# A change to a kernel

A Trainium2 kernel in Tile. Each change is traced through the code before it is run; then its result is given, and at the end why.

## The inputs

From the reference program:

~~~python
D_MODEL = 1024
BATCH = 1
SEQ = 256
DEPTH = 2
GRID_W = 64
CTX_LEN = 256
N_MIXERS = 2
N_A_LAYERS = (DEPTH + N_MIXERS - 1) // N_MIXERS
N_B_LAYERS = DEPTH // N_MIXERS
DN_ALPHA = (2.0 * DEPTH) ** 0.25
DN_BETA = (8.0 * DEPTH) ** -0.25
LN_EPS = 1e-5
CHUNK = 128
ROWS_PER_CHUNK = CHUNK // GRID_W
A_WIDTH = D_MODEL
A_HEADS = 8
A_GROUP = A_WIDTH // A_HEADS
GLA_HEADS = 4
GLA_DK = D_MODEL // 2 // GLA_HEADS
GLA_DV = D_MODEL // GLA_HEADS
GLA_QK = GLA_HEADS * GLA_DK
GLA_V = GLA_HEADS * GLA_DV
GLA_GATE_RANK = 16
GLA_TAU = 16.0
GLA_CHUNK = 64
GLA_IN = 2 * GLA_QK + 2 * GLA_V + 2 * GLA_GATE_RANK
PEER_HEADS = 8
PEER_NKEYS = 128
PEER_EXPERTS = PEER_NKEYS * PEER_NKEYS
PEER_QDIM = 128
PEER_HALF = PEER_QDIM // 2
PEER_TOPK = 16
PEER_BLOCK = 128
CHUNK_2 = 64
PE_DIM = 256
EPS = 1e-6
M_HEADS = 4
M_DK = 256
M_DV = 256
M_QK = M_HEADS * M_DK
M_V = M_HEADS * M_DV
CONV_K = 4
R_HEADS = 4
R_DK = 256
R_DV = 512
R_QK = R_HEADS * R_DK
R_V = R_HEADS * R_DV
def setup_inputs(seed=0):
    out = dict(first_inputs(seed))
    for name, value in second_inputs(seed + 1).items():
        if name != "x":
            out[name + "_2"] = value
    return out
def setup_inputs(seed=0):
    import zlib
    import numpy as np
    out = dict(_drawn_inputs(seed))
    spreads = {}
    factors = {'ctx': 3.191,
     'c_ctx': 4.461,
     'b_mod': 3.118,
     'a_norm_g': 8.0,
     'a_norm_b': 8.0,
     'a_b_s': 22.276,
     'b_w_gate': 2.992,
     'b_gate_bias': 8.0,
     'b_gn_g': 36.356,
     'conv_b_2': 8.0,
     'm_norm_g_2': 3.063,
     'r_norm_g_2': 2.778,
     'b_ff2_2': 3.299,
     'norm3_g_2': 14.737}
    for name, (base, spread) in spreads.items():
        noise = np.random.default_rng([zlib.crc32(name.encode()), seed]).standard_normal(out[name].shape)
        drawn = base * np.exp(spread * noise) if base else spread * noise
        out[name] = __import__('jax').numpy.asarray(drawn.astype(out[name].dtype))
    for name, factor in factors.items():
        out[name] = (out[name] * factor).astype(out[name].dtype)
    return out
~~~

## The kernel

This version passes the check below. Parts that the changes do not touch are left out, as marked.

~~~python
from contextlib import ExitStack
import numpy as np
import concourse.bass as bass
import concourse.tile as tile
import concourse.bacc as bacc
from concourse import mybir
from concourse.bass_utils import run_bass_kernel_spmd
F = mybir.dt.float32
R = mybir.dt.float32r
F16 = mybir.dt.float16
U32 = mybir.dt.uint32
U8 = mybir.dt.uint8
AF = mybir.ActivationFunctionType
OP = mybir.AluOpType
AX = mybir.AxisListType.X
D = 1024
ALPHA = (2.0 * 2) ** 0.25
LN_EPS = 1e-5
RMS_EPS = 1e-6
PIECES = ((0, 44), (44, 42), (86, 42))
SUB = 22
NEG = -3.0e38
WSCALE = 16384.0
LOOK = 2
class Nil:
    def __getattr__(self, _):
        return self
    def __call__(self, *a, **k):
        return self
    def __getitem__(self, _):
        return self
NIL = Nil()
def drain(gen):
    for _ in gen:
        pass
def braid(main, n_main, side, n_side):
    done = 0.0
    for _ in main:
        done += n_side / max(n_main, 1)
        while done >= 1.0:
            done -= 1.0
            next(side, None)
        yield
    for _ in side:
        yield
class Body:
    def __init__(self, nc, tc, sb, ps, dram, order):
        self.nc, self.tc, self.sb, self.pp, self.dram = nc, tc, sb, ps, dram
        self.order = order
        self.dry = order is None
        self.asked = []
        self.cur = self.n_dma = self.n_split = self.live = 0
        self.raw, self.ready = {}, {}
        self.uid = 0
        self.mm, self.tr = nc.tensor.matmul, nc.tensor.transpose
        self.tick, self.due = 0, []
    def t(self, shape, dt=F, tag="", bufs=1):
        if self.dry:
            return NIL
        self.uid += 1
        return self.sb.tile(shape, dt, tag=tag, name=f"{tag}_{self.uid}", bufs=bufs)
    def p(self, shape, tag):
        if self.dry:
            return NIL
        self.uid += 1
        return self.pp.tile(shape, F, tag=tag, name=f"{tag}_{self.uid}", bufs={"acc": 4, "u": 2, "s": 2}[tag])
    def r4(self):
        return self.t([128, 1024], F, "r4", 3)
    def r2(self):
        return self.t([128, 512], F, "k2", 2)
    def r1(self):
        return self.t([128, 256], F, "k1", 6)
    def slot(self, shape, dt=F):
        return self.t(shape, dt, "H", 4)
    def act(self, out, in_, f=AF.Copy, **k):
        self.nc.scalar.activation(out, in_, f, **k)
    def row(self, name, off, n=1024, tile_=None):
        r = self.r4() if tile_ is None else tile_
        if not self.dry:
            a = self.dram[name]
            self.nc.sync.dma_start(r[:, :n], bass.AP(tensor=a.tensor, offset=a.offset + off, ap=[[0, 128], [1, n]]))
        return r
    def later(self, fn, n=1):
        if not self.dry:
            self.due.append((self.tick + n, fn))
    def settle(self, all_=True):
        while self.due and (all_ or any(t <= self.tick for t, _ in self.due)):
            now = [d for d in self.due if all_ or d[0] <= self.tick]
            self.due = [d for d in self.due if not (all_ or d[0] <= self.tick)]
            for _, fn in now:
                fn()
    def W(self, name, i, split=True):
        if self.dry:
            self.asked.append((name, i, split))
            return (NIL, NIL) if split else NIL
        assert self.order[self.cur] == (name, i, split)
        o = self.order
        while True:
            while self.n_dma < len(o) and self.live < 4:
                nm, j, _ = o[self.n_dma]
                raw = self.t([128, 1024], F, "raw", 4)
                self.nc.sync.dma_start(raw, self.dram[nm][j])
                self.raw[self.n_dma] = raw
                self.n_dma += 1
                self.live += 1
            if self.n_split < len(o) and self.n_split <= self.cur + LOOK and self.n_split < self.n_dma:
                if not o[self.n_split][2]:
                    if self.n_split > self.cur:
                        break
                    self.ready[self.n_split] = self.raw.pop(self.n_split)
                else:
                    raw = self.raw.pop(self.n_split)
                    h, l = self.t([128, 1024], R, "wh", 3), self.t([128, 1024], R, "wl", 3)
                    self.act(h, raw)
                    self.nc.vector.tensor_sub(l, raw, h.bitcast(F))
                    self.ready[self.n_split] = (h, l)
                self.live -= 1
                self.n_split += 1
                continue
            break
        self.tick += 1
        self.settle(False)
        got = self.ready.pop(self.cur)
        self.cur += 1
        return got
    def mm_b(self, ps, w, x, n=128, cols=slice(None)):
        (wh, wl), (xh, xl) = w, x
        for k in range(8):
            a, b = wh[:, k * n:(k + 1) * n], wl[:, k * n:(k + 1) * n]
            self.mm(ps, a, xh[:, k, cols], start=k == 0, stop=False)
            self.mm(ps, a, xl[:, k, cols], start=False, stop=False)
            self.mm(ps, b, xh[:, k, cols], start=False, stop=k == 7)
    def mm_a(self, ps, w, xh, xl, start, stop):
        wh, wl = w
        for t in range(2):
            a, b = xh[:, t * 128:(t + 1) * 128], xl[:, t * 128:(t + 1) * 128]
            for d in range(2):
                self.mm(ps[t][d], a, wh[:, d * 512:(d + 1) * 512], start=start, stop=False)
            for d in range(2):
                self.mm(ps[t][d], a, wl[:, d * 512:(d + 1) * 512], start=False, stop=False)
            for d in range(2):
                self.mm(ps[t][d], b, wh[:, d * 512:(d + 1) * 512], start=False, stop=stop)
    def accs(self):
        return [[self.p([128, 512], "acc") for _ in range(2)] for _ in range(2)]
    def gemm_a(self, name, first, x, kd=8, ps=None, split_x=None):
        ps = self.accs() if ps is None else ps
        for k in range(kd):
            self.mm_a(ps, self.W(name, first + k), x[0][:, k, :], x[1][:, k, :], k == 0, k == kd - 1)
            yield
        self.out = ps
    def run_a(self, *a, **k):
        drain(self.gemm_a(*a, **k))
        return self.out
    def xt(self, src, dst, scale=None, shift=None, nk=8, off=0, tag="s"):
        v = self.nc.vector
        pend = None
        for j in range(nk // 2):
            ps = self.p([128, 2, 256], tag)
            for k in range(2):
                for t in range(2):
                    self.tr(ps[:, k, t * 128:(t + 1) * 128], src(t, 2 * j + k), self.ident)
            h, l = dst[0][:, 2 * j:2 * j + 2, off:off + 256], dst[1][:, 2 * j:2 * j + 2, off:off + 256]
            if scale is None:
                y = ps
            else:
                y = self.t([128, 2, 256], F, "k2", 2)
                for k in range(2):
# ... lines 168 to 170 left out
                    else:
                        v.tensor_scalar(y[:, k], ps[:, k], s, shift(2 * j + k), op0=OP.mult, op1=OP.add)
            self.act(h, y)
            if pend is not None:
                v.tensor_sub(*pend)
            pend = (l, y, h.bitcast(F))
            yield
        v.tensor_sub(*pend)
    def xt_tiles(self):
        return self.t([128, 8, 256], R, "xth"), self.t([128, 8, 256], R, "xtl")
    def rstd(self, out, var, eps, n=1):
        self.nc.vector.tensor_scalar(out, var, eps, None, op0=OP.add)
        self.nc.gpsimd.tensor_tensor(out, out, self.mhalf if n == 1 else self.mhalf4, op=OP.pow)
    def norm(self, x, n=1024):
        v = self.nc.vector
        nb = max(1, n // 512)
        st, mv = self.t([128, 2, 6], F, "st", 2), self.t([128, 2], F, "mv", 2)
        for j in range(nb):
            v.bn_stats(st[:, j], x[:, j * (n // nb):(j + 1) * (n // nb)])
        v.bn_aggr(mv, st[:, :nb])
        r = self.t([128, 1], F, "rs", 2)
        self.rstd(r, mv[:, 1:2], LN_EPS)
        v.tensor_scalar(x, x, mv[:, 0:1], r, op0=OP.subtract, op1=OP.mult)
    def row_of(self, i, j, s):
        r = self.r4()
        for d in range(2):
            ps = self.p([128, 512], "s")
            for k in range(4):
                src = self.mT[:, i, j, 4 * d + k, s:s + 1]
                self.mm(ps[:, k * 128:(k + 1) * 128], src.to_broadcast([128, 128]), self.ident, start=True, stop=True)
            self.act(r[:, d * 512:(d + 1) * 512], ps)
        return r
    def consts(self):
        nc = self.nc
        self.cst = self.t([128, self.n_cst], F, "cst")
        self.col = self.t([128, self.n_col], F, "col")
        self.cT = self.t([128, 8, 2], F, "cT")
        nc.sync.dma_start(self.cT, self.dram["cT"])
        nc.sync.dma_start(self.cst, self.dram["cst"])
        nc.sync.dma_start(self.col, self.dram["col"])
        self.xl, self.xc = self.t([128, 2, 1024], F, "xl"), self.t([128, 2, 1024], F, "xc")
        self.ident = self.cst[:, 0:128]
        self.upper = self.cst[:, 128:256]
        self.iota = self.t([128, 128, 4], F16, "iota")
        self.rank = self.t([128, 16, 16], F16, "rank")
        if not self.dry:
            io = self.k1()
            nc.sync.dma_start(io[:, 0:128], self.dram["iota"])
            self.nc.vector.tensor_copy(self.iota, io[:, 0:128, None].to_broadcast([128, 128, 4]))
            self.nc.vector.tensor_copy(self.rank, io[:, 0:16, None].to_broadcast([128, 16, 16]))
        self.nc.scalar.activation(self.cT, self.cT, AF.Silu)
        self.mT = self.t([128, 2, 6, 8, 2], F, "mT")
        self.mhalf4 = self.t([128, 4], F, "mhalf")
        self.nc.vector.memset(self.mhalf4, -0.5)
        self.mhalf = self.mhalf4[:, 0:1]
    def c(self, name, a=0, n=None):
        o, w = COLS[name]
        n = w - a if n is None else n
        return self.col[:, o + a:o + a + n]
    def mods(self, i, j):
        ps = self.p([128, 8, 2], "s")
        for d in range(8):
            w = self.W(f"mod{i}", j * 8 + d, False)
            for k in range(8):
                self.mm(ps[:, d, :], w[:, k * 128:(k + 1) * 128], self.cT[:, k, :], start=k == 0, stop=k == 7)
            if d < 7:
                yield
        b = self.c("bmod", i * 48 + j * 8, 8)
        out = self.mT[:, i, j]
        self.nc.vector.tensor_tensor(out, ps, b[:, :, None].to_broadcast([128, 8, 2]) if not self.dry else NIL, op=OP.add)
        if j in (1, 4):
            self.nc.vector.tensor_scalar(out, out, 1.0, None, op0=OP.add)
        yield
    def fold(self, i, j, ln, s):
        f = self.t([128, 2, 8], F, "fold", 2)
        v = self.nc.vector
        sc, sh = self.mT[:, i, j + 1, :, s], self.mT[:, i, j, :, s]
        g, b = self.c("lngT", ln * 8, 8), self.c("lnbT", ln * 8, 8)
        v.tensor_mul(f[:, 0], g, sc)
        v.tensor_mul(f[:, 1], b, sc)
        v.tensor_add(f[:, 1], f[:, 1], sh)
        return (lambda k: f[:, 0, k:k + 1]), (lambda k: f[:, 1, k:k + 1])
    def affine(self, x, ln, eng):
        g, b = self.row("ln_g", ln * 1024), self.row("ln_b", ln * 1024)
        for t in range(2):
            eng.tensor_tensor(x[:, t], x[:, t], g, op=OP.mult)
            eng.tensor_tensor(x[:, t], x[:, t], b, op=OP.add)
    def resid(self, x, ps, g):
        v = self.nc.vector
        for t in range(2):
            tm = self.r4()
            for d in range(2):
                v.tensor_mul(tm[:, d * 512:(d + 1) * 512], ps[t][d], g[:, d * 512:(d + 1) * 512])
            v.scalar_tensor_tensor(x[:, t], x[:, t], ALPHA, tm, op0=OP.mult, op1=OP.add)
    def mixer0(self):
        v, nc = self.nc.vector, self.nc
        X = {0: self.xl, 1: self.xc}
        for s, n in ((1, "ctx"), (0, "x")):
            nc.sync.dma_start(X[s], self.dram[n])
        xh, xl = self.slot([128, 8, 512], R), self.slot([128, 8, 512], R)
        drain(self.mods(0, 0))
        drain(self.mods(0, 1))
        for s in (0, 1):
            drain(self.xt(lambda t, k: X[s][:, t, k * 128:(k + 1) * 128], (xh, xl),
                          lambda k: self.mT[:, 0, 1, k, s:s + 1], lambda k: self.mT[:, 0, 0, k, s:s + 1], off=256 * s))
        V, U = self.slot([128, 4, 1024]), self.slot([128, 4, 1024])
        def group(name, g, x):
            ps = [self.p([128, 512], "acc") for _ in range(4)]
            for kp in range(4):
                wh, wl = self.W(name, g * 4 + kp)
                for k in range(2):
                    a, b = wh[:, k * 512:(k + 1) * 512], wl[:, k * 512:(k + 1) * 512]
                    for t in range(4):
                        c = slice(t * 128, (t + 1) * 128)
                        first, last = kp + k == 0, kp == 3 and k == 1
                        self.mm(ps[t], x[0][:, 2 * kp + k, c], a, start=first, stop=False)
                        self.mm(ps[t], x[0][:, 2 * kp + k, c], b, start=False, stop=False)
                        self.mm(ps[t], x[1][:, 2 * kp + k, c], a, start=False, stop=last)
            return ps
        gr, br = self.row("a_g", 0), self.row("a_b", 0)
        sts = [self.t([128, 2, 6], F, f"mst{t}") for t in range(4)]
        for g in (2, 3):
            ps = group("ain", g, (xh, xl))
            for t in range(4):
                o = V[:, t, (g - 2) * 512:(g - 1) * 512]
                self.act(o, ps[t], AF.Gelu_apprx_tanh)
                v.bn_stats(sts[t][:, g - 2], o)
        for t in range(4):
            mv, r = self.t([128, 2], F, "mv", 2), self.t([128, 1], F, "rs", 2)
            v.bn_aggr(mv, sts[t])
            self.rstd(r, mv[:, 1:2], LN_EPS)
            v.tensor_scalar(V[:, t], V[:, t], mv[:, 0:1], r, op0=OP.subtract, op1=OP.mult)
            v.tensor_mul(V[:, t], V[:, t], gr)
            v.tensor_add(V[:, t], V[:, t], br)
        drain(self.mods(0, 2))
        ws = self.r4() if self.dry else self.r4().rearrange("p (h q) -> p h q", q=128)
        nc.sync.dma_start(ws, self.dram["wsT"])
        for g in (0, 1):
            ps = group("ain", g, (xh, xl))
            for t in range(4):
                self.act(U[:, t, g * 512:(g + 1) * 512], ps[t], AF.Gelu_apprx_tanh)
            for h in range(4 * g, 4 * g + 4):
                p = self.p([128, 4, 128], "u")
                self.mm(p, ws[:, h, :], V[:, :, h * 128:(h + 1) * 128], start=True, stop=True)
                u = U[:, :, h * 128:(h + 1) * 128]
                v.scalar_tensor_tensor(u, p, self.c("bsT", h, 1), u, op0=OP.add, op1=OP.mult)
        uh, ul = self.slot([128, 8, 512], R), self.slot([128, 8, 512], R)
        for s in (0, 1):
            drain(self.xt(lambda t, k: U[:, 2 * s + t, k * 128:(k + 1) * 128], (uh, ul), off=256 * s, tag="u"))
        gs = [self.row_of(0, 2, s) for s in range(2)]
        for g in (0, 1):
            ps = group("aout", g, (uh, ul))
            c = slice(g * 512, (g + 1) * 512)
            for t in (2, 3, 0, 1):
                s = t // 2
                tm = self.r2()
                v.tensor_mul(tm, ps[t], gs[s][:, c])
                x = X[s][:, t % 2, c]
                v.scalar_tensor_tensor(x, x, ALPHA, tm, op0=OP.mult, op1=OP.add)
            if g == 0:
                drain(self.mods(0, 3))
                drain(self.mods(0, 4))
    def hat_xt(self, x, fold, space=None):
        if space is None:
            xt = self.xt_tiles()
        else:
            sp = self.slot([128, 2, 8, 256], R)
            xt = (sp[:, 0], sp[:, 1])
        yield from self.xt(lambda t, k: x[:, t, k * 128:(k + 1) * 128], xt, *fold)
        self.xt_out = xt
    def routing(self, li, x):
        v, nc = self.nc.vector, self.nc
        pk = {n: self.t([128, 256], F16, "pk" + n) for n in ("i1", "i2", "wh", "wl")}
        self.pk = pk
        v16 = [self.t([128, 8, 2, 16], F, f"v16{t}") for t in range(2)]
        iu = [self.t([128, 8, 2, 16], U32, f"iu{t}") for t in range(2)]
        tv = [self.t([128, 8, 16], F, f"tv{t}") for t in range(2)]
        tp = [self.t([128, 8, 16], U32, f"tp{t}") for t in range(2)]
        keys = self.t([128, 256], F, "keys")
        nc.sync.dma_start(keys, self.dram["keys"][li])
        def top(val, idx, src, tmp):
            v.max(val[:, 0:8], src)
            v.max_index(idx[:, 0:8], val[:, 0:8], src)
            v.match_replace(tmp, val[:, 0:8], src, NEG)
            v.max(val[:, 8:16], tmp)
            v.max_index(idx[:, 8:16], val[:, 8:16], tmp)
        def pick(h, t, sc):
            if self.dry:
                return
            tmp = self.t([128, 256], F, "k1", 6)
            for s in range(2):
                top(v16[t][:, h, s], iu[t][:, h, s], sc[:, s * 128:(s + 1) * 128], tmp[:, s * 128:(s + 1) * 128])
            cand = self.t([128, 256], F, "k1", 6)
            for a, b, m, o in ((0, 4, 16, 0), (4, 16, 4, 64)):
                v.tensor_tensor(cand[:, o:o + (b - a) * m].rearrange("p (a b) -> p a b", b=m),
                                v16[t][:, h, 0, a:b, None].to_broadcast([128, b - a, m]),
                                v16[t][:, h, 1, None, 0:m].to_broadcast([128, b - a, m]), op=OP.add)
            top(tv[t][:, h], tp[t][:, h], cand[:, 0:112], tmp[:, 0:112])
        pend = None
        for h in range(8):
            ps = self.p([128, 256], "s")
            self.mm_b(ps, self.W(f"wq{li}", h), x)
            q = self.t([128, 256], F, "k1", 6)
            self.act(q, ps)
            yield
            for t in range(2):
                sc = self.p([128, 256], "s")
                self.mm(sc, q[:, t * 128:(t + 1) * 128], keys, start=True, stop=True)
                if pend is not None:
                    pick(*pend)
                pend = (h, t, sc)
                yield
        pick(*pend)
        for t in range(2):
            if self.dry:
                for _ in range(4):
                    yield
                continue
            pf = tp[t].rearrange("p a b -> p (a b)")
            f = self.t([128, 2, 128], F, "k1", 6)
            g = self.t([128, 2, 128], U32, "k1", 6)
            v.tensor_copy(f[:, 0], pf)
            v.tensor_scalar(g[:, 0], pf, 2, 2, op0=OP.logical_shift_right, op1=OP.logical_shift_left)
            v.tensor_copy(f[:, 1], g[:, 0])
            v.tensor_scalar(g[:, 0], pf, 15, None, op0=OP.bitwise_and)
            v.tensor_scalar(g[:, 1], pf, 4, None, op0=OP.logical_shift_right)
            gf = self.t([128, 2, 128], F, "k1", 6)
            v.tensor_copy(gf, g)
            m = self.t([128, 2, 128], F, "k1", 6)
            ab = self.t([128, 2, 128], F16, "k1", 6)
            v.tensor_scalar(m[:, 0], f[:, 0], 64.0, None, op0=OP.is_ge)
            v.tensor_scalar(m[:, 1], f[:, 1], 0.25, -12.0, op0=OP.mult, op1=OP.add)
            v.tensor_sub(f[:, 0], f[:, 0], f[:, 1])
            v.tensor_sub(m[:, 1], m[:, 1], gf[:, 1])
# ... lines 405 to 408 left out
            v.tensor_add(ab[:, 1], gf[:, 0], f[:, 0])
            idf = self.t([128, 2, 8, 16], F16, "k1", 6)
            v.tensor_copy(idf, iu[t].rearrange("p h s k -> p s h k"))
            yield
            I = self.t([128, 2, 128], F, "k1", 6)
            for s in range(2):
                oh = self.t([128, 8, 16, 16], F16, "r4", 3)
                av = ab[:, s].rearrange("p (h k) -> p h k", k=16)
                v.tensor_tensor(oh, av[:, :, None, :].to_broadcast([128, 8, 16, 16]),
                                self.rank[:, None, :, :].to_broadcast([128, 8, 16, 16]), op=OP.is_equal)
                v.tensor_tensor(oh, oh, idf[:, s, :, :, None].to_broadcast([128, 8, 16, 16]), op=OP.mult)
                for w in (8, 4, 2):
                    v.tensor_add(oh[:, :, 0:w], oh[:, :, 0:w], oh[:, :, w:2 * w])
                v.tensor_add(I[:, s].rearrange("p (h k) -> p h k", k=16), oh[:, :, 0], oh[:, :, 1])
                yield
            w = self.k1()[:, 0:128].rearrange("p (a b) -> p a b", b=16)
            v.tensor_tensor(w, tv[t], tv[t][:, :, 0:1].to_broadcast([128, 8, 16]), op=OP.subtract)
            self.act(w, w, AF.Exp)
            sm = self.t([128, 8], F, "sm")
            v.tensor_reduce(sm, w, axis=AX, op=OP.add)
            v.reciprocal(sm, sm)
            v.tensor_scalar(sm, sm, WSCALE, None, op0=OP.mult)
            v.tensor_tensor(w, w, sm[:, :, None].to_broadcast([128, 8, 16]), op=OP.mult)
            yield
            ps = self.p([128, 3, 128], "s")
            self.tr(ps[:, 0], I[:, 0], self.ident)
            self.tr(ps[:, 1], I[:, 1], self.ident)
            self.tr(ps[:, 2], w.rearrange("p a b -> p (a b)"), self.ident)
            c = slice(t * 128, (t + 1) * 128)
            v.tensor_copy(pk["i1"][:, c], ps[:, 0])
            v.tensor_copy(pk["i2"][:, c], ps[:, 1])
# ... lines 440 to 442 left out
    def up(self, li, piece, x, H):
        c0, n = PIECES[piece]
        for pr in range(n // 2):
            ps = self.p([128, 2, 256], "u")
            for j in range(2):
                self.mm_b(ps[:, j], self.W(f"u{li}", c0 + 2 * pr + j), x)
                if j == 0:
                    yield
            s, o = divmod(2 * pr, SUB)
            self.later(lambda h=H[s][:, o:o + 2, :], ps=ps: self.act(h, ps, AF.Gelu_apprx_tanh))
            yield
        self.settle()
    def gate(self, piece, H):
        v, nc = self.nc.vector, self.nc
        c0, n = PIECES[piece]
        nxt = None
        def build(t0):
            if self.dry:
                return NIL, NIL, NIL
            P = self.t([128, 2, 128, 4], F16, "k2", 2)
            q, qh, ql = (self.t([128, 2, 44, 4], F16, k, b) for k, b in (("Q", 1), ("Qh", 2), ("Ql", 2)))
            pk = {k: a[:, t0:t0 + 8].rearrange("p (g k) -> p g k", g=2)[:, :, None, :] for k, a in self.pk.items()}
            v.tensor_tensor(P, self.iota[:, None].to_broadcast([128, 2, 128, 4]),
                            pk["i1"].to_broadcast([128, 2, 128, 4]), op=OP.is_equal)
            sh = [128, 2, n, 4]
            v.tensor_tensor(q[:, :, :n], self.iota[:, None, c0:c0 + n].to_broadcast(sh), pk["i2"].to_broadcast(sh), op=OP.is_equal)
            for o, w in ((qh, "wh"), (ql, "wl")):
                v.tensor_tensor(o[:, :, :n], q[:, :, :n], pk[w].to_broadcast(sh), op=OP.mult)
            return P, qh, ql
        def mult(t0, ps):
            for s in range(2):
                a, b = s * SUB, min(n, (s + 1) * SUB)
                h = H[s][:, 0:b - a, t0:t0 + 8]
                if not self.dry:
                    v.scalar_tensor_tensor(h, ps[:, :, a:b].rearrange("p k c -> p c k"), 1.0 / WSCALE, h,
                                           op0=OP.mult, op1=OP.mult)
        nxt, pend = build(0), None
        for t0 in range(0, 256, 8):
# ... lines 481 to 484 left out
            for k in range(8):
                g, j = k // 4, k % 4
                self.mm(ps[:, k, :], P[:, g, :, j], qh[:, g, :n, j], start=True, stop=False)
                self.mm(ps[:, k, :], P[:, g, :, j], ql[:, g, :n, j], start=False, stop=True)
            if pend is not None:
                mult(*pend)
            pend = (t0, ps)
            yield
        mult(*pend)
    def down(self, li, piece, H, acc):
        c0, n = PIECES[piece]
        def prep(c):
            s, o = divmod(c, SUB)
            h, l = self.t([128, 256], R, "ah", 3), self.t([128, 256], R, "al", 3)
            self.act(h, H[s][:, o, :])
            self.nc.vector.tensor_sub(l, H[s][:, o, :], h.bitcast(F))
            return h, l
        q = [prep(0), prep(1)]
# ... lines 503 to 513 left out
        def with_side(gen, n, key):
            if key in sides:
                gen = braid(gen, n, *sides[key])
            drain(gen)
        def hs(p):
            Hs[p] = [self.slot([128, SUB, 256]) for _ in range(2)]
            return Hs[p]
        def part(gen, n):
            for _ in range(n):
                if next(gen, self) is self:
                    return
                yield
# ... lines 526 to 534 left out
    def post(self, x, acc, g, j, s):
        g = self.row_of(*g)
        yield
        v = self.nc.vector
        for t in range(2):
            tm = self.r4()
            for d in range(2):
                v.tensor_mul(tm[:, d * 512:(d + 1) * 512], acc[t][d], g[:, d * 512:(d + 1) * 512])
            v.scalar_tensor_tensor(x[:, t], x[:, t], ALPHA, tm, op0=OP.mult, op1=OP.add)
            yield
            self.norm(x[:, t])
            yield
    def bc(self, ap, shape):
        return NIL if self.dry else ap.to_broadcast(shape)
    def gla_gates(self, x, wsp):
# ... lines 550 to 555 left out
        ps = self.p([32, 256], "s")
        self.mm_b(ps, (gh, gl), x, n=32)
# ... lines 558 to 560 left out
        for d in range(2):
# ... lines 562 to 564 left out
            A, M = self.r4v(), self.r4v()
# ... lines 566 to 589 left out
            yield d
    def k1(self):
        return self.t([128, 256], F, "k1", 6)
    def r4v(self):
        r = self.r4()
        return r if self.dry else r.rearrange("p (h t) -> p h t", h=4)
    def ch(self, ap):
        return NIL if self.dry else ap.rearrange("p h (c i) -> p h c i", c=4)
    def sums(self, tot, order):
        e = self.t([128, 4, 4], F, "esum", 2)
        v = self.nc.vector
        v.memset(e[:, :, order[0]:order[0] + 1], 0.0)
        for a, b in zip(order, order[1:]):
            v.tensor_add(e[:, :, b:b + 1], e[:, :, a:a + 1], tot[:, :, a:a + 1])
        return e
    def c64(self, ap):
        return self.bc(ap[:, :, :, None], [128, 4, 4, 64])
    def gla_ctx(self, x):
        nc, v = self.nc, self.nc.vector
        A = self.slot([128, 5632])
# ... lines 610 to 620 left out
        ps = self.accs()
# ... lines 622 to 625 left out
        for d in gates:
# ... lines 627 to 631 left out
            X = self.r4v()
# ... lines 633 to 664 left out
    def gla_lat(self, x):
        nc, v = self.nc, self.nc.vector
        C = self.slot([128, 5632])
# ... lines 668 to 682 left out
        ps = self.accs()
        gv = self.gemm_a("bv", 0, x, ps=ps)
        K = []
        for d in gates:
# ... lines 687 to 691 left out
            T = self.slot([128, 5, 1024])
# ... lines 693 to 700 left out
            E = self.r4v()
# ... lines 702 to 705 left out
            E = self.r4v()
# ... lines 707 to 709 left out
            E = self.r4v()
# ... lines 711 to 738 left out
        ps = self.run_a("br", 0, x)
# ... lines 740 to 750 left out
        def att(h, d):
# ... lines 752 to 754 left out
            J = (slice(0, 128), slice(128, 256))
# ... lines 756 to 770 left out
        ps = self.accs()
# ... lines 772 to 793 left out
    def head_norm(self, ps, out, eps, scale=None):
        v, n = self.nc.vector, len(ps)
        w = 1024 // n if n == 4 else 512
        st, mv = self.t([128, 4, 6], F, "hst", 2), self.t([128, 4, 2], F, "hmv", 2)
# ... lines 798 to 817 left out
    def rms(self, x):
        xs = []
        for t in range(2):
            scr, y = self.r4(), self.r4()
            ss = self.t([128, 1], F, "rs", 2)
            self.act(scr, x[:, t], AF.Square, scale=1.0 / 32, accum_out=ss)
            self.rstd(ss, ss, RMS_EPS)
            self.nc.vector.tensor_scalar(y, x[:, t], ss, None, op0=OP.mult)
            xs.append(y)
        return xs
    def rms_xt(self, x, name, L, xt):
        xs = self.rms(x)
        drain(self.xt(lambda t, k: xs[t][:, k * 128:(k + 1) * 128], xt, lambda k: self.c(name, L * 8 + k, 1)))
        return xt
    def block2(self, L, x):
        nc, v = self.nc, self.nc.vector
        xt = self.rms_xt(x, "n1", L, self.xt_tiles())
        def view(a_, o_, n_, pat_, **k):
            return a_ if self.dry else a_[:, o_:o_ + n_].rearrange(pat_, **k)
# ... lines 837 to 849 left out
        ga, gb, gm_, gz, one = (self.k1()[0:4] for _ in range(5))
# ... lines 851 to 854 left out
        self.act(ga, ga, AF.Ln, bias=1.0)
        v.tensor_scalar(gb, gp[:, 1], bf, 0.0, op0=OP.add, op1=OP.min)
        v.tensor_sub(gb, gb, ga)
        v.tensor_tensor_scan(gz, one, gb, 0.0, op0=OP.mult, op1=OP.add)
        v.tensor_scalar(ga, gp[:, 0], bi, None, op0=OP.add)
        v.tensor_sub(ga, ga, gz)
        v.tensor_tensor_scan(gm_, one, ga, 0.0, op0=OP.mult, op1=OP.max)
        v.tensor_add(gz, gz, gm_)
        tp = self.p([128, 2, 2, 4], "s")
# ... lines 864 to 882 left out
        B = self.slot([128, 4104])
        mv = view(B, 0, 2056, "p (t h e) -> p t h e", t=2, h=4)
# ... lines 885 to 887 left out
        ps = self.run_a(f"kmv{L}", 0, xt)
# ... lines 889 to 896 left out
        ps = self.run_a(f"kmo{L}", 0, xt)
        self.gated(ps, mo, br, ng, AF.Sigmoid)
        nums = {}
        DS = []
# ... lines 901 to 951 left out
        RS = []
# ... lines 953 to 962 left out
        for g in range(2):
            br = self.row("b_in", L * N_IN + RV_OFF + g * 1024)
            ps = self.run_a(f"krv{L}", g * 8, xt)
            for t in range(2):
                for c in range(2):
                    o = slice(g * 1024 + c * 512, g * 1024 + (c + 1) * 512)
                    v.tensor_add(rv[:, t, o], ps[t][c], br[:, c * 512:(c + 1) * 512])
        for g in range(2):
            br = self.row("b_in", L * N_IN + RV_OFF + 2048 + g * 1024)
            ng = self.row("rn_g", L * 2048 + g * 1024)
            ps = self.run_a(f"krg{L}", g * 8, xt)
            self.gated(ps, rg[:, :, g * 1024:(g + 1) * 1024], br, ng, AF.Silu)
        for t in range(2):
            ps = [self.p([128, 512], "acc") for _ in range(4)]
            for h in range(4):
                e = slice(h * 512, (h + 1) * 512)
                if t == 0:
                    self.mm(ps[h], RS[h][:, 0:128], rv[:, 0, e], start=True, stop=True)
                else:
                    self.mm(ps[h], RS[h][:, 128:256], rv[:, 0, e], start=True, stop=False)
                    self.mm(ps[h], RS[h][:, 256:384], rv[:, 1, e], start=False, stop=True)
            y1, y2 = self.r4(), self.r4()
            self.head_norm(ps, [y1[:, 0:512], y1[:, 512:1024], y2[:, 0:512], y2[:, 512:1024]], RMS_EPS)
            v.tensor_mul(rg[:, t, 0:1024], rg[:, t, 0:1024], y1)
            nc.gpsimd.tensor_tensor(rg[:, t, 1024:2048], rg[:, t, 1024:2048], y2, op=OP.mult)
        G = self.slot([128, 2, 2, 1024])
        for j, nm in enumerate(("kgm", "kgr")):
            br = self.row("b_in", L * N_IN + GM_OFF + j * 1024)
            ps = self.run_a(f"{nm}{L}", 0, xt)
            self.gated(ps, G[:, j], br, None, AF.Sigmoid)
        ps = self.run_a(f"kbm{L}", 0, ym)
# ... lines 994 to 999 left out
        ps = self.run_a(f"kbr{L}", 0, (yh, yl), kd=16)
# ... lines 1001 to 1007 left out
        ps = self.run_a(f"kout{L}", 0, xm)
        self.add_to(x, ps)
        xt = self.rms_xt(x, "n2", L, self.xt_tiles())
        br = self.row("b_ff2", L * 1024)
        for t in range(2):
            nc.gpsimd.tensor_tensor(x[:, t], x[:, t], br, op=OP.add)
        acc = self.accs()
        fq = []
        for n in range(34):
            if n < 32:
                ps = self.p([128, 256], "u")
                self.mm_b(ps, self.W(f"cff{L}", n), xt)
                f, h, l = self.k1(), self.t([128, 256], R, "ah", 3), self.t([128, 256], R, "al", 3)
                self.act(f, ps, AF.Relu, bias=self.c("bff", L * 32 + n, 1))
                self.act(h, f, AF.Square)
                v.tensor_mul(f, f, f)
                v.tensor_sub(l, f, h.bitcast(F))
                fq.append((h, l))
            if n >= 2:
                h, l = fq.pop(0)
                self.mm_a(acc, self.W(f"kff{L}", n - 2), h, l, n == 2, n == 33)
        self.add_to(x, acc)
        pt = self.slot([128, 2, 2, 256], R)
        pr = self.t([128, 2, 256], F, "k2", 2)
        nc.sync.dma_start(pr, self.dram["pT"][L])
        self.act(pt[:, 0], pr)
        v.tensor_sub(pt[:, 1], pr, pt[:, 0].bitcast(F))
        pp = self.slot([128, 2, 1024])
        ps = self.run_a(f"kpe{L}", 0, (pt[:, 0], pt[:, 1]), kd=2)
# ... lines 1037 to 1040 left out
        ps = self.run_a(f"kpg{L}", 0, xt)
        for t in range(2):
            for c in range(2):
                s, o = self.r2(), slice(c * 512, (c + 1) * 512)
                self.act(s, ps[t][c], AF.Sigmoid)
                v.tensor_mul(s, s, pp[:, t, o])
                v.tensor_add(x[:, t, o], x[:, t, o], s)
    def add_to(self, x, ps):
        for t in range(2):
            for c in range(2):
                o = x[:, t, c * 512:(c + 1) * 512]
                self.nc.vector.tensor_add(o, o, ps[t][c])
    def gated(self, ps, out, br, ng, f):
        v = self.nc.vector
        for t in range(2):
            for c in range(2):
                o = out[:, t, c * 512:(c + 1) * 512]
                v.tensor_add(o, ps[t][c], br[:, c * 512:(c + 1) * 512])
                self.act(o, o, f)
            if ng is not None:
                self.nc.gpsimd.tensor_tensor(out[:, t], out[:, t], ng, op=OP.mult)
    def scores(self, p, qk, h):
        for k in range(2):
            q, kk = qk[:, 2 * h + k, :], qk[:, 8 + 2 * h + k, :]
            self.mm(p[:, 0:256], kk[:, 0:128], q, start=k == 0, stop=k == 1)
        for k in range(2):
            q, kk = qk[:, 2 * h + k, :], qk[:, 8 + 2 * h + k, :]
            self.mm(p[:, 256:384], kk[:, 128:256], q[:, 128:256], start=k == 0, stop=k == 1)
N_IN = 12296
RV_OFF = 4096 + 8 + 2048
GM_OFF = RV_OFF + 4096
COLS = {}
def _cols(parts):
    o = 0
    out = []
    for n, a in parts:
        a = a.reshape(128, -1)
        COLS[n] = (o, a.shape[1])
        o += a.shape[1]
        out.append(a)
    return np.ascontiguousarray(np.concatenate(out, axis=1))
def _tcol(a):
    return a.reshape(-1, 128).T
def _cunits(w):
    n = w.shape[1] // 128
    return np.ascontiguousarray(w.reshape(8, 128, n, 128).transpose(2, 1, 0, 3)).reshape(n, 128, 1024)
def _kunits(w):
    k, n = w.shape[0] // 128, w.shape[1] // 1024
    return np.ascontiguousarray(w.reshape(k, 128, n, 1024).transpose(2, 0, 1, 3)).reshape(n * k, 128, 1024)
def _junits(w):
    n = w.shape[1] // 512
    return np.ascontiguousarray(w.reshape(4, 2, 128, n, 512).transpose(3, 0, 2, 1, 4)).reshape(n * 4, 128, 1024)
def _tiles(x):
    return np.ascontiguousarray(x.reshape(2, 128, 1024).transpose(1, 0, 2))
STAGE = None
def body(b, out):
    nc, v = b.nc, b.nc.vector
    b.consts()
    dump = lambda x: nc.sync.dma_start(out, x)
    b.mixer0()
    for s, x in ((1, b.xc), (0, b.xl)):
# ... lines 1102 to 1108 left out
    def late1():
        yield from b.hat_xt(b.xl, b.fold(0, 3, 0, 0))
        b.affine(b.xl, 0, nc.gpsimd)
        yield
# ... lines 1113 to 1118 left out
    def mods1():
        for j in (2, 3, 4, 5):
            yield from b.mods(1, j)
    def late2():
        yield from b.hat_xt(b.xc, b.fold(1, 0, 1, 1), True)
# ... lines 1124 to 1135 left out
    ps = b.gla_lat(b.xt_out)
    drain(b.post(b.xl, ps, (1, 2, 0), None, 0))
    if STAGE == "xa1hat":
        return dump(b.xl)
    drain(b.hat_xt(b.xl, b.fold(1, 3, 2, 0)))
    b.affine(b.xl, 2, nc.gpsimd)
    acc = b.peer(1, b.xt_out)
    drain(b.post(b.xl, acc, (1, 5, 0), None, 0))
    b.affine(b.xl, 3, v)
    if STAGE == "xb1":
        return dump(b.xl)
    b.rot = b.t([128, 2048], F, "xc")
    nc.sync.dma_start(b.rot, b.dram["rot"])
    for L in range(2):
        b.block2(L, b.xl)
    fg = b.row("final_g", 0)
    xs = b.rms(b.xl)
    for t in range(2):
        v.tensor_mul(b.xl[:, t], xs[t], fg)
        nc.sync.dma_start(out[:, t], b.xl[:, t])
def kernel(**I):
    I = {k: np.asarray(v) for k, v in I.items()}
    a = {}
    f32 = np.float32
    a["x"], a["ctx"] = _tiles(I["x"][0]), _tiles(I["ctx"][0])
    a["cT"] = np.ascontiguousarray(np.stack([_tcol(I["c"][0]), _tcol(I["c_ctx"])], axis=-1))
    col = [("bmod", np.concatenate([_tcol(I["b_mod"][i]) for i in range(2)], axis=1)),
           ("lngT", np.concatenate([_tcol(I["ln_g"][i, j]) for i in range(2) for j in range(2)], axis=1)),
           ("lnbT", np.concatenate([_tcol(I["ln_b"][i, j]) for i in range(2) for j in range(2)], axis=1)),
           ("bsT", I["a_b_s"][0].T),
           ("gbT", _tcol(I["b_gate_bias"][0].reshape(-1)))]
    b2 = I["b_in_2"]
    tc2 = lambda m: np.concatenate([_tcol(m[L]) for L in range(2)], axis=1)
    col += [("n1", tc2(I["norm1_g_2"])), ("n2", tc2(I["norm2_g_2"])), ("n3", tc2(I["norm3_g_2"])),
            ("bcm", tc2(b2[:, 0:2048])), ("bcr", tc2(b2[:, 4104:6152])), ("cb", tc2(I["conv_b_2"])),
            ("cw", np.concatenate([_tcol(I["conv_w_2"][L, j]) for L in range(2) for j in range(4)], axis=1)),
            ("bff", tc2(I["b_ff1_2"]))]
    bif = np.zeros((128, 4), f32)
    for L in range(2):
        for j in range(2):
            bif[0:4, L * 2 + j] = b2[L, 4096 + 4 * j:4100 + 4 * j]
    col.append(("bif", bif))
    a["col"] = _cols(col)
    eye = np.eye(128, dtype=f32)
    r = np.arange(128)
    a["cst"] = np.ascontiguousarray(np.concatenate([
        eye, np.where(r[:, None] > r[None, :], f32(-1e30), f32(0)).astype(f32)], axis=1))
    a["iota"] = np.ascontiguousarray(np.broadcast_to(np.arange(128, dtype=f32), (128, 128)))
    for i in range(2):
        a[f"mod{i}"] = _cunits(I["w_mod"][i])
        a[f"wq{i}"] = _cunits(I["p_w_q"][i])
        a[f"u{i}"] = np.ascontiguousarray(I["p_u"][i].reshape(128, 128, 8, 128).transpose(1, 3, 2, 0)).reshape(128, 128, 1024)
        a[f"v{i}"] = np.ascontiguousarray(I["p_v"][i].reshape(128, 128, 1024).transpose(1, 0, 2))
    ky = np.zeros((2, 128, 256), f32)
    for i in range(2):
        for s in range(2):
            ky[i, s * 64:(s + 1) * 64, s * 128:(s + 1) * 128] = I["p_keys"][i, s].T
    a["keys"] = ky
    a["ain"], a["aout"] = _junits(I["a_w_in"][0]), _junits(I["a_w_out"][0])
    a["wsT"] = np.ascontiguousarray(I["a_w_s"][0].transpose(2, 0, 1))
    a["ln_g"], a["ln_b"] = I["ln_g"].reshape(-1), I["ln_b"].reshape(-1)
    a["a_g"], a["a_b"] = I["a_norm_g"].reshape(-1), I["a_norm_b"].reshape(-1)
    w = I["b_w_in"][0]
    a["bq"], a["bk"], a["bv"], a["br"] = _cunits(w[:, 0:512]), _cunits(w[:, 512:1024]), _kunits(w[:, 1024:2048]), _kunits(w[:, 2048:3072])
    a["bgl"] = np.ascontiguousarray(w[:, 3072:3104].reshape(8, 128, 32).transpose(1, 0, 2)).reshape(128, 256)
    wg = np.zeros((2, 32, 512), f32)
    for d in range(2):
        wg[d, 16 * d:16 * d + 16] = I["b_w_gate"][0, d]
    a["wg"] = wg
    a["bout"] = _kunits(I["b_w_out"][0])
    a["gn_g"] = I["b_gn_g"].reshape(-1)
    ns = np.zeros((128, 4, 128), f32)
    for h in range(4):
        ns[h, h] = -1.0
# ... lines 1210 to 1214 left out
    gam = [np.where(df >= 0, np.exp(np.maximum(df, 0) * lg[h]) / 16.0, 0.0) for h in range(4)]
    a["rot"] = np.ascontiguousarray(np.concatenate(gam + [np.cos(ang), np.sin(ang), ns.reshape(128, 512)], axis=1).astype(f32))
    w2 = I["w_in_2"]
    gif = []
    for L in range(2):
        w = w2[L]
        a[f"cm{L}"] = _cunits(w[:, 0:2048])
        a[f"kmv{L}"], a[f"kmo{L}"] = _kunits(w[:, 2048:3072]), _kunits(w[:, 3072:4096])
        gif.append(w[:, 4096:4104].reshape(8, 128, 8).transpose(1, 0, 2).reshape(128, 64))
        a[f"cr{L}"] = _cunits(w[:, 4104:6152])
        a[f"krv{L}"], a[f"krg{L}"] = _kunits(w[:, 6152:8200]), _kunits(w[:, 8200:10248])
        a[f"kgm{L}"], a[f"kgr{L}"] = _kunits(w[:, 10248:11272]), _kunits(w[:, 11272:12296])
        a[f"kbm{L}"], a[f"kbr{L}"], a[f"kout{L}"] = _kunits(I["w_bm_2"][L]), _kunits(I["w_br_2"][L]), _kunits(I["w_out_2"][L])
        a[f"cff{L}"], a[f"kff{L}"] = _cunits(I["w_ff1_2"][L]), _kunits(I["w_ff2_2"][L])
        a[f"kpg{L}"], a[f"kpe{L}"] = _kunits(I["w_pe_gate_2"][L]), _kunits(I["w_pe_2"][L])
    a["gif"] = np.stack(gif)
    a["pT"] = np.ascontiguousarray(I["p_2"][:, 0].reshape(2, 256, 2, 128).transpose(0, 3, 2, 1))
    a["b_in"], a["mn_g"], a["rn_g"] = b2.reshape(-1), I["m_norm_g_2"].reshape(-1), I["r_norm_g_2"].reshape(-1)
    a["b_ff2"], a["final_g"] = I["b_ff2_2"].reshape(-1), I["final_g_2"]
    n_cst, n_col = a["cst"].shape[1], a["col"].shape[1]
    dry = Body(NIL, NIL, NIL, NIL, NIL, None)
    dry.n_cst, dry.n_col = n_cst, n_col
    body(dry, NIL)
    nc = bacc.Bacc("TRN2", target_bir_lowering=False, num_devices=1)
    dram = {n: nc.dram_tensor(f"in_{n}", v.shape, F, kind="ExternalInput").ap() for n, v in a.items()}
    out = nc.dram_tensor("out", (128, 2, 1024), F, kind="ExternalOutput").ap()
    with tile.TileContext(nc) as tc, ExitStack() as st:
        sb = st.enter_context(tc.tile_pool(name="sb", bufs=1))
        ps = st.enter_context(tc.tile_pool(name="ps", bufs=1, space=bass.MemoryType.PSUM))
        st.enter_context(tc.manual_schedule())
        b = Body(nc, tc, sb, ps, dram, dry.asked)
        b.n_cst, b.n_col = n_cst, n_col
        body(b, out)
    used = {f"in_{n}": v for n, v in a.items()}
    res = run_bass_kernel_spmd(nc, [used], core_ids=[0])
    y = res.results[0]["out"]
    return np.ascontiguousarray(np.asarray(y).transpose(1, 0, 2)).reshape(1, 256, 1024)
~~~

## The check

Each version is built for the chip and then run in the instruction-level simulator with its race detector on. The run must end, and the outputs must be finite and agree with the reference within bounds. A version can fail by a data race, a semaphore race, a deadlock, NaN or inf, wrong values, a read of memory that it has not written, or a refusal by the build. The simulator fills memory that was never written with NaN and refuses most reads of bytes that still belong to an earlier tile. Tile gives a tile its slot at its first write; tiles of one tag take their slots in the order in which the code first writes them, while other ready work may be reordered; a deadlock over slots is found when the kernel is built.

## Change 1, to the kernel above

~~~diff
--- before.py
+++ after.py
@@ -49,7 +49,7 @@
         self.order = order
         self.dry = order is None
         self.asked = []
-        self.cur = self.n_dma = self.n_split = self.live = 0
+        self.cur = self.n_dma = self.n_split = self.live = self.ahead = 0
         self.raw, self.ready = {}, {}
         self.uid = 0
         self.mm, self.tr = nc.tensor.matmul, nc.tensor.transpose
@@ -103,21 +103,24 @@
                 self.raw[self.n_dma] = raw
                 self.n_dma += 1
                 self.live += 1
-            if self.n_split < len(o) and self.n_split <= self.cur + LOOK and self.n_split < self.n_dma:
+            if self.n_split < self.n_dma and self.ahead <= LOOK:
+                raw = self.raw.pop(self.n_split)
                 if not o[self.n_split][2]:
-                    if self.n_split > self.cur:
-                        break
-                    self.ready[self.n_split] = self.raw.pop(self.n_split)
+                    self.ready[self.n_split] = raw
                 else:
-                    raw = self.raw.pop(self.n_split)
                     h, l = self.t([128, 1024], R, "wh", 3), self.t([128, 1024], R, "wl", 3)
                     self.act(h, raw)
                     self.nc.vector.tensor_sub(l, raw, h.bitcast(F))
                     self.ready[self.n_split] = (h, l)
-                self.live -= 1
+                    self.live -= 1
+                    self.ahead += 1
                 self.n_split += 1
                 continue
             break
+        if split:
+            self.ahead -= 1
+        else:
+            self.live -= 1
         self.tick += 1
         self.settle(False)
         got = self.ready.pop(self.cur)
@@ -204,8 +207,9 @@
         nc = self.nc
         self.cst = self.t([128, self.n_cst], F, "cst")
         self.col = self.t([128, self.n_col], F, "col")
-        self.cT = self.t([128, 8, 2], F, "cT")
-        nc.sync.dma_start(self.cT, self.dram["cT"])
+        self.cT = self.t([128, 8, 32], F, "cT")
+        self.nc.vector.memset(self.cT, 0.0)
+        nc.sync.dma_start(self.cT[:, :, 0:2], self.dram["cT"])
         nc.sync.dma_start(self.cst, self.dram["cst"])
         nc.sync.dma_start(self.col, self.dram["col"])
         self.xl, self.xc = self.t([128, 2, 1024], F, "xl"), self.t([128, 2, 1024], F, "xc")
@@ -218,7 +222,7 @@
             nc.sync.dma_start(io[:, 0:128], self.dram["iota"])
             self.nc.vector.tensor_copy(self.iota, io[:, 0:128, None].to_broadcast([128, 128, 4]))
             self.nc.vector.tensor_copy(self.rank, io[:, 0:16, None].to_broadcast([128, 16, 16]))
-        self.nc.scalar.activation(self.cT, self.cT, AF.Silu)
+        self.nc.scalar.activation(self.cT[:, :, 0:2], self.cT[:, :, 0:2], AF.Silu)
         self.mT = self.t([128, 2, 6, 8, 2], F, "mT")
         self.mhalf4 = self.t([128, 4], F, "mhalf")
         self.nc.vector.memset(self.mhalf4, -0.5)
@@ -228,18 +232,26 @@
         n = w - a if n is None else n
         return self.col[:, o + a:o + a + n]
     def mods(self, i, j):
-        ps = self.p([128, 8, 2], "s")
+        v = self.nc.vector
+        ps = self.p([128, 256], "s")
+        bias = self.k1()
+        self.nc.sync.dma_start(bias, self.dram["b_mod"][i * 6 + j] if not self.dry else NIL)
+        for k in range(8):
+            w = self.W(f"mod{i}", j * 8 + k, False)
+            for g in range(4):
+                self.mm(ps[32 * g:32 * g + 32, :], self.cT[:, k, :], w[:, g * 256:(g + 1) * 256],
+                        start=k == 0, stop=k == 7, tile_position=(0, 32 * g))
+            yield
+        row = self.k1()
+        if j in (1, 4):
+            v.scalar_tensor_tensor(row, ps, 1.0, bias, op0=OP.add, op1=OP.add)
+        else:
+            v.tensor_add(row, ps, bias)
+        tp = self.p([128, 8, 32], "s")
         for d in range(8):
-            w = self.W(f"mod{i}", j * 8 + d, False)
-            for k in range(8):
-                self.mm(ps[:, d, :], w[:, k * 128:(k + 1) * 128], self.cT[:, k, :], start=k == 0, stop=k == 7)
-            if d < 7:
-                yield
-        b = self.c("bmod", i * 48 + j * 8, 8)
-        out = self.mT[:, i, j]
-        self.nc.vector.tensor_tensor(out, ps, b[:, :, None].to_broadcast([128, 8, 2]) if not self.dry else NIL, op=OP.add)
-        if j in (1, 4):
-            self.nc.vector.tensor_scalar(out, out, 1.0, None, op0=OP.add)
+            g = slice(32 * (d // 2), 32 * (d // 2) + 32)
+            self.tr(tp[:, d, :], row[g, (d % 2) * 128:(d % 2 + 1) * 128], self.ident[g, g])
+        v.tensor_copy(self.mT[:, i, j], tp[:, :, 0:2])
         yield
     def fold(self, i, j, ln, s):
         f = self.t([128, 2, 8], F, "fold", 2)
@@ -288,16 +300,16 @@
                         self.mm(ps[t], x[1][:, 2 * kp + k, c], a, start=False, stop=last)
             return ps
         gr, br = self.row("a_g", 0), self.row("a_b", 0)
-        sts = [self.t([128, 2, 6], F, f"mst{t}") for t in range(4)]
+        sts = self.t([128, 4, 2, 6], F, "mst")
         for g in (2, 3):
             ps = group("ain", g, (xh, xl))
             for t in range(4):
                 o = V[:, t, (g - 2) * 512:(g - 1) * 512]
                 self.act(o, ps[t], AF.Gelu_apprx_tanh)
-                v.bn_stats(sts[t][:, g - 2], o)
+                v.bn_stats(sts[:, t, g - 2], o)
         for t in range(4):
             mv, r = self.t([128, 2], F, "mv", 2), self.t([128, 1], F, "rs", 2)
-            v.bn_aggr(mv, sts[t])
+            v.bn_aggr(mv, sts[:, t])
             self.rstd(r, mv[:, 1:2], LN_EPS)
             v.tensor_scalar(V[:, t], V[:, t], mv[:, 0:1], r, op0=OP.subtract, op1=OP.mult)
             v.tensor_mul(V[:, t], V[:, t], gr)
@@ -1159,8 +1171,10 @@
     f32 = np.float32
     a["x"], a["ctx"] = _tiles(I["x"][0]), _tiles(I["ctx"][0])
     a["cT"] = np.ascontiguousarray(np.stack([_tcol(I["c"][0]), _tcol(I["c_ctx"])], axis=-1))
-    col = [("bmod", np.concatenate([_tcol(I["b_mod"][i]) for i in range(2)], axis=1)),
-           ("lngT", np.concatenate([_tcol(I["ln_g"][i, j]) for i in range(2) for j in range(2)], axis=1)),
+    bm = np.zeros((12, 4, 32, 256), f32)
+    bm[:, :, 0] = bm[:, :, 1] = I["b_mod"].reshape(12, 4, 256)
+    a["b_mod"] = bm.reshape(12, 128, 256)
+    col = [("lngT", np.concatenate([_tcol(I["ln_g"][i, j]) for i in range(2) for j in range(2)], axis=1)),
            ("lnbT", np.concatenate([_tcol(I["ln_b"][i, j]) for i in range(2) for j in range(2)], axis=1)),
            ("bsT", I["a_b_s"][0].T),
            ("gbT", _tcol(I["b_gate_bias"][0].reshape(-1)))]
@@ -1182,7 +1196,7 @@
         eye, np.where(r[:, None] > r[None, :], f32(-1e30), f32(0)).astype(f32)], axis=1))
     a["iota"] = np.ascontiguousarray(np.broadcast_to(np.arange(128, dtype=f32), (128, 128)))
     for i in range(2):
-        a[f"mod{i}"] = _cunits(I["w_mod"][i])
+        a[f"mod{i}"] = _kunits(I["w_mod"][i])
         a[f"wq{i}"] = _cunits(I["p_w_q"][i])
         a[f"u{i}"] = np.ascontiguousarray(I["p_u"][i].reshape(128, 128, 8, 128).transpose(1, 3, 2, 0)).reshape(128, 128, 1024)
         a[f"v{i}"] = np.ascontiguousarray(I["p_v"][i].reshape(128, 128, 1024).transpose(1, 0, 2))
~~~

### Trace

1. Hunks in order.
- `__init__`: a new host counter `self.ahead`.
- `W`: the split look-ahead is bounded by `ahead`; unsplit units release `live` at the call. Tags "raw" (4 slots), "wh", "wl" (3 each).
- `consts`: `cT` grows to [128, 8, 32], is zeroed, columns 0:2 are loaded and passed through Silu.
- `mods`: new matmul form with four column tiles into one [128, 256] tile of tag "s"; `bias` and `row` on tag "k1"; eight transposes into `tp` [128, 8, 32], tag "s"; copy to `mT`.
- `mixer0`: four `mst` tiles become one [128, 4, 2, 6].
- `kernel`: new DRAM input `b_mod` [12, 128, 256]; "bmod" leaves `col`; `mod{i}` uses `_kunits`.

2. `W`, first calls. The order starts with 16 unsplit units. Call 0: units 0 to 3 are fetched (live 4), all four move to `ready`, then `live` drops to 3. Call 1 fetches unit 4 into the slot of unit 0, whose matmuls the caller has already written. Can a raw slot be taken from a unit not yet read? `live` counts every raw tile not yet split or returned, and the decrement for a returned unit follows the fetch loop. It cannot.

3. `W`, split units and mixed runs. `ahead <= LOOK` admits three outstanding splits, the current unit included, which equals the 3 slots of "wh" and "wl". At call 13 unit 16 is fetched and split at once, which frees `live`, so 17 and 18 follow and `ahead` reaches 3. Call 16: nothing splits, `ahead` becomes 2. Call 17 splits unit 19 into the slot of unit 16, already consumed. Can the current unit be missing from `ready`? If `n_split == cur`, every earlier unit was returned, so `ahead` is 0 and `live` is below 4 or the unit is fetched; it is processed. The pop is safe.

4. `cT`. The memset covers all 256 columns, the DMA and Silu touch 0:2 after it under Tile's tracking. Columns 2:32 stay zero. Growth is under 1 KiB per partition; no total can be formed.

5. Layout. `_kunits` of a [1024, 6144] matrix gives unit `j*8+k` = rows `128k..128k+127`, columns of block j. With `lhsT = cT[:, k, :]` ([128, 32]) and `rhs = w[:, g*256:(g+1)*256]`, partition `32g+s` holds stream s, features `256g..256g+255`. `bm[ij, g, s]` holds the matching bias for s = 0, 1 and zeros elsewhere. Transpose d reads features `256*(d//2) + 128*(d%2) = 128d`, so `tp[:, d, s]` matches `mT[:, i, j, d, s]`. The indices agree.

6. Accumulation. Four groups are open in one bank: k = 0 issues `start=True` for g = 0 to 3 at partitions 0, 32, 64, 96. Does one start clear another's bits? The Trainium skill, page "PSUM — Partial Sum Buffer", states that the cleared region is the bank times the quadrants written, and that groups in different quadrants are independent; it also allows column tiles to share a bank. `tile_position=(0, 32 * g)` matches the output's start partition. All 128 partitions of `ps` are written before `row` reads them. This part closes.

7. The transposes. d = 0, 1 read `row[0:32]` with `ident[0:32, 0:32]`; d = 2, 3 read partitions 32:64; d = 4, 5 read 64:96; d = 6, 7 read 96:128. The Trainium skill, page "TensorE: Matmul & The Clock Gate", states that the row tile follows the start partition of the SBUF operands, and that matmuls in distinct row groups run concurrently, starting a few nanoseconds apart. These eight instructions therefore come from four row tiles. Where do they write? `tp` is 8 × 32 × 4 = 1024 bytes per partition, one bank. Each output `tp[:, d, :]` covers all 128 partitions, so all four quadrants, at bytes `128d..128d+127`.

8. Is d = 2 kept apart from d = 1? They are neighbours on TensorE with no instruction, wait or manual dependency between them. The column ranges are disjoint, and Tile gives two TensorE instructions into one bank queue order only, which does not cover different row tiles; its rule asks for one PSUM tile per row tile. The Trainium skill, page "PSUM — Partial Sum Buffer", states that different row tiles may not access one bank at the same time, that software must synchronise them, and that two such writes into one bank and quadrant raised the collision error at 4 or more fp32 columns; here each writes 32. In-order start and end of matmuls does not prevent overlap. The same holds for d = 3 to 4 and d = 5 to 6. This is a PSUM bank conflict, first met in `mods(0, 0)`, the first work of `mixer0`.

9. Could the build refuse first? Start partitions 0, 32, 64, 96 are legal tile positions. The transposes carry no `tile_position`; how the builder derives it is not shown, so a refusal is possible but not established. `tensor_add(row, ps, bias)` has one PSUM input and one SBUF input, both from partition 0, which is legal.

10. Slots in `mixer0`. `mods` holds `ps`, whose last reader writes `row`, then `tp`: two of the two "s" slots, and `tp` needs no slot held by a later reader. `bias` and `row` take two of six "k1" slots. The drained calls cannot block.

11. Slots in `mods1`. `bias` holds a "k1" slot and `ps` an "s" slot over 8 yields, and the generator now yields 9 times in place of 8. The old `ps` was held over 7 yields. Whether the braided main work, in that span, holds the other five "k1" slots or the other "s" slot for readers that themselves come behind the write waiting for a slot decides a build deadlock. The lines that braid `mods1` are left out in `body` and `peer`; of the printed candidates, `up` uses tag "u" only, while `routing` uses both "s" and "k1". The question stays open.

12. `mst`. `sts[:, t, 0]` and `sts[:, t, 1]` are written for g = 2, 3 before `bn_aggr` reads `sts[:, t]`. `c("bmod")` has no remaining printed user, and the other offsets come from `COLS` by name.

13. Weighing. The counters, layout and accumulation close. The open risks at build time, a slot deadlock in the braid and a refusal of the transposes, rest on lines not printed. The fault that the printed lines show is the set of writes from four row tiles into the single bank of `tp`, present on every call of `mods`. The forecast is a PSUM bank conflict reported as a race in the first `mods` call.

Verdict before the run: it fails with a data race (chance of passing: 25 in 100).

### Result

The version failed with a data race.

~~~text
PsumBankConflict: PSUM bank conflict (core 0): PE WRITE(s_27_145) and the earlier PE WRITE(s_27_145) both use PSUM bank 1, partitions 0-31, and nothing orders them: the earlier instruction is PE instruction #34 and engine PE is only synchronized with PE instructions through #32. PSUM collision: two Tensor Engine matmuls from different row tiles (stationary operands at SBUF partitions 0 and 32, tiling mode 32x128) write the same PSUM bank quadrant (partitions 0-127 and 0-127) without ordering. The PE array runs different row tiles of one tiling mode concurrently; on trn2 this is NRT error 1004 (PSUM_COLLISION) at 4 or more fp32 columns per matmul and silently wrong sums at 1-2 columns.
Prior Instruction I-147 :  PE Matmult out=[dt.float32@s_27_145_set+32:[[256, 128], [1, 32]]] in=[dt.float32@cst_1_63_set:[[256, 32], [1, 32]], dt.float32@k1_26_143_set+128:[[256, 32], [1, 128]]] start_tensor_calc=True stop_tensor_calc=True is_transpose=True tile_size=(32, 128) tile_position=(0, 0) 
Current Instruction I-148 :  PE Matmult out=[dt.float32@s_27_145_set+64:[[256, 128], [1, 32]]] in=[dt.float32@cst_1_63_set+8224:[[256, 32], [1, 32]], dt.float32@k1_26_143_set+8192:[[256, 32], [1, 128]]] start_tensor_calc=True stop_tensor_calc=True is_transpose=True tile_size=(32, 128) tile_position=(32, 0) 
~~~

## Trying a fix

Step 8 found it: I-147 (d = 1, SBUF partition 0) and I-148 (d = 2, partition 32) both write `s_27_145` in bank 1. The repair needs one row tile: two 128-row transposes of `row` suffice, and need no extra PSUM tile.

~~~diff
--- before.py
+++ after.py
@@ -248,9 +248,9 @@
         else:
             v.tensor_add(row, ps, bias)
-        tp = self.p([128, 8, 32], "s")
-        for d in range(8):
-            g = slice(32 * (d // 2), 32 * (d // 2) + 32)
-            self.tr(tp[:, d, :], row[g, (d % 2) * 128:(d % 2 + 1) * 128], self.ident[g, g])
-        v.tensor_copy(self.mT[:, i, j], tp[:, :, 0:2])
+        tp = self.p([128, 2, 128], "s")
+        for d in range(2):
+            self.tr(tp[:, d, :], row[:, d * 128:(d + 1) * 128], self.ident)
+        v.tensor_copy(self.mT[:, i, j].rearrange("p (g c) s -> p g c s", c=2),
+                      tp.rearrange("p c (g s) -> p g c s", s=32)[:, :, :, 0:2])
         yield
     def fold(self, i, j, ln, s):
~~~

Both transposes span all rows, so queue order suffices. `tp[:, c, 32g+s]` holds feature block 2g + c, which the copy puts at `mT[:, i, j, 2g+c, s]`; rows 2 to 31 of each group are finite. `tp` stays at 1024 bytes in one "s" slot. The copy's split and permuted view is a small risk. The larger one is older: `bias` on "k1" and the ninth yield in the left-out braid of `mods1`. Chance of passing: 77 in 100.

The patched version passed the check.

The run confirms that two full-height transposes clear the bank conflict and that the split and permuted copy builds and gives right values; the patched version was not run on a chip. The patch cures the fault and adds no wait. It gives up only the eight 32-row transposes. "The repair needs one row tile" is too strong: one PSUM tile per row tile would also do. The printed lines show no other place to mend.

## Why change 1 failed

The rule that decides the case is in the message and in the Trainium skill, page "PSUM — Partial Sum Buffer": different row tiles may not write one bank at the same time, and software must synchronise them. Before the change, `mods` had no transposes, and its matmuls read all 128 partitions.

A chip would meet the fault too: that page reports error 1004 at 4 or more fp32 columns, and each transpose writes 32 (not run on a chip).

The trace in hindsight. The forecast was right, by the real cause: steps 7 and 8 decided it, and both hold.

Step 9 left the builder's tile position open: it accepted the transposes and derived their positions from the operand partitions. Step 11 rested on left-out lines of `body` and `peer`: the build found no slot deadlock, and the patched version holds `ps` and `bias` over the same yields. That version also keeps the counters in `W`, the column-tiled accumulation and `mst`, and it passes in the simulator; the passing run does not contain the eight replaced transposes, so it does not test the indices that step 5 gives for them. No second fault showed.

To carry over. When a change slices matmul or transpose operands at partitions 32, 64 or 96, list each instruction's row tile and its PSUM bank. TensorE writes from different row tiles of one tiling mode into one bank and quadrant can collide, even at disjoint columns, unless something beyond queue order keeps them apart.
